# Expert output scratch: visit bound, initialisation of unvisited rows, and the end-of-visits wait

A Trainium2 kernel in raw Bass, reviewed for correctness before it was run.

## The reference

~~~python
import jax, jax.numpy as jnp
from jax import lax
import numpy as np
D_MODEL = 1024
BATCH = 1
SEQ = 1024
DEPTH = 1
MEM_LEN = 256
D_MIX = D_MODEL
GLA_WIDTH = D_MIX // 2
GLA_HEADS = 4
GLA_DV = GLA_WIDTH // GLA_HEADS
GLA_DK = GLA_DV // 2
GLA_KEY_WIDTH = GLA_HEADS * GLA_DK
GATE_RANK = 16
GATE_TAU = 16.0
CHUNK = 64
CONV_WIDTH = D_MIX - GLA_WIDTH
CONV_KERNEL = 31
IN_SIZES = (GLA_KEY_WIDTH, GLA_KEY_WIDTH, GLA_WIDTH, GLA_WIDTH, GATE_RANK, GATE_RANK, 2 * CONV_WIDTH)
IN_WIDTH = sum(IN_SIZES)
XATTN_HEADS = 4
XATTN_DH = D_MODEL // XATTN_HEADS
N_EXPERTS = 32
TOP_K = 4
D_FF_EXPERT = D_MODEL
SWIGLU_ALPHA = 1.702
SWIGLU_LIMIT = 7.0
MOE_BLOCK = 128
RMS_EPS = 1e-6
LN_EPS = 1e-5
kernel_name = "hybrid_gla_conformer_moe_encoder"
def rms_norm(x, g):
    xf = x.astype(jnp.float32)
    y = xf * lax.rsqrt(jnp.mean(xf * xf, axis=-1, keepdims=True) + RMS_EPS)
    return (y * g.astype(jnp.float32)).astype(x.dtype)
def layer_norm(x, g, b):
    xf = x.astype(jnp.float32)
    mu = jnp.mean(xf, axis=-1, keepdims=True)
    var = jnp.mean(jnp.square(xf - mu), axis=-1, keepdims=True)
    y = (xf - mu) * lax.rsqrt(var + LN_EPS)
    return (y * g.astype(jnp.float32) + b.astype(jnp.float32)).astype(x.dtype)
def gla_direction(q, k, v, log_a, strict):
    B, H, S, dk = q.shape
    dv = v.shape[-1]
    n = S // CHUNK
    qc = q.astype(jnp.float32).reshape(B, H, n, CHUNK, dk)
    kc = k.astype(jnp.float32).reshape(B, H, n, CHUNK, dk)
    vc = v.astype(jnp.float32).reshape(B, H, n, CHUNK, dv)
    bcum = jnp.cumsum(log_a.astype(jnp.float32).reshape(B, H, n, CHUNK, dk), axis=-2)
    b_last = bcum[..., -1:, :]
    idx = jnp.arange(CHUNK)
    mask = (idx[:, None] > idx[None, :]) if strict else (idx[:, None] >= idx[None, :])
    diff = bcum[..., :, None, :] - bcum[..., None, :, :]
    decay = jnp.exp(jnp.where(mask[:, :, None], diff, -jnp.inf))
    scores = jnp.einsum('bhnid,bhnjd,bhnijd->bhnij', qc, kc, decay)
    o_intra = jnp.einsum('bhnij,bhnjv->bhniv', scores, vc)
    u = jnp.einsum('bhncd,bhncv->bhndv', kc * jnp.exp(b_last - bcum), vc)
    a_chunk = jnp.exp(b_last[..., 0, :])
    def step(state, inp):
        a, uc = inp
        return a[..., None] * state + uc, state
    init = jnp.zeros((B, H, dk, dv), jnp.float32)
    _, s_in = lax.scan(step, init, (jnp.moveaxis(a_chunk, 2, 0), jnp.moveaxis(u, 2, 0)))
    s_in = jnp.moveaxis(s_in, 0, 2)
    o_inter = jnp.einsum('bhncd,bhndv->bhncv', qc * jnp.exp(bcum), s_in)
    return (o_intra + o_inter).reshape(B, H, S, dv)
def gla_group(q, k, v, r, gf, gb, w2_f, b_f, w2_b, b_b, norm_g):
    B, S, _ = q.shape
    def heads(t, d):
        return t.reshape(B, S, GLA_HEADS, d).transpose(0, 2, 1, 3)
    qh = heads(q, GLA_DK) * (GLA_DK ** -0.5)
    kh = heads(k, GLA_DK)
    vh = heads(v, GLA_DV)
    la_f = heads(jax.nn.log_sigmoid((gf @ w2_f + b_f).astype(jnp.float32)) / GATE_TAU, GLA_DK)
    la_b = heads(jax.nn.log_sigmoid((gb @ w2_b + b_b).astype(jnp.float32)) / GATE_TAU, GLA_DK)
    flip = lambda t: t[:, :, ::-1]
    o_f = gla_direction(qh, kh, vh, la_f, strict=False)
    o_b = flip(gla_direction(flip(qh), flip(kh), flip(vh), flip(la_b), strict=True))
    o = rms_norm(o_f + o_b, norm_g)
    o = o.transpose(0, 2, 1, 3).reshape(B, S, GLA_WIDTH)
    return (o * jax.nn.silu(r.astype(jnp.float32))).astype(q.dtype)
def conv_group(glu_in, conv_w, conv_b, ln_g, ln_b):
    a, g = jnp.split(glu_in, 2, axis=-1)
    u = a * jax.nn.sigmoid(g)
    pad = (CONV_KERNEL - 1) // 2
    y = lax.conv_general_dilated(
        u, conv_w[:, None, :].astype(u.dtype), window_strides=(1,), padding=[(pad, pad)],
        dimension_numbers=('NWC', 'WIO', 'NWC'), feature_group_count=CONV_WIDTH) + conv_b
    return jax.nn.silu(layer_norm(y, ln_g, ln_b))
def memory_cross_attention(h, m, wq, wk, wv, wo):
    B, S, _ = h.shape
    M = m.shape[1]
    q = (h @ wq).reshape(B, S, XATTN_HEADS, XATTN_DH)
    k = (m @ wk).reshape(B, M, XATTN_HEADS, XATTN_DH)
    v = (m @ wv).reshape(B, M, XATTN_HEADS, XATTN_DH)
    s = jnp.einsum('bqhd,bkhd->bhqk', q, k).astype(jnp.float32) * (XATTN_DH ** -0.5)
    p = jax.nn.softmax(s, axis=-1).astype(v.dtype)
    o = jnp.einsum('bhqk,bkhd->bqhd', p, v).reshape(B, S, D_MODEL)
    return o @ wo
def moe_ffn(h, router_w, router_b, w_up, b_up, w_down, b_down):
    B, S, D = h.shape
    T = B * S
    ht = h.reshape(T, D)
    logits = (ht @ router_w + router_b).astype(jnp.float32)
    top_vals, top_idx = lax.top_k(logits, TOP_K)
    gates = jax.nn.softmax(top_vals, axis=-1)
    A = T * TOP_K
    flat_e = top_idx.reshape(A)
    flat_tok = jnp.arange(A, dtype=jnp.int32) // TOP_K
    order = jnp.argsort(flat_e, stable=True)
    sorted_e = flat_e[order]
    sorted_tok = flat_tok[order]
    counts = jnp.bincount(flat_e, length=N_EXPERTS)
    padded = ((counts + MOE_BLOCK - 1) // MOE_BLOCK) * MOE_BLOCK
    starts = jnp.cumsum(counts) - counts
    pends = jnp.cumsum(padded)
    pstarts = pends - padded
    rank = jnp.arange(A, dtype=jnp.int32) - starts[sorted_e]
    dest = pstarts[sorted_e] + rank
    n_blocks = (A + N_EXPERTS * (MOE_BLOCK - 1) + MOE_BLOCK - 1) // MOE_BLOCK
    n_rows = n_blocks * MOE_BLOCK
    xs = jnp.zeros((n_rows, D), ht.dtype).at[dest].set(ht[sorted_tok])
    block_start = jnp.arange(n_blocks, dtype=pends.dtype) * MOE_BLOCK
    block_e = jnp.clip(jnp.searchsorted(pends, block_start, side='right'), 0, N_EXPERTS - 1)
    def expert_block(args):
        xb, e = args
        gu = xb @ w_up[e] + b_up[e]
        x_glu = jnp.minimum(gu[:, :D_FF_EXPERT], SWIGLU_LIMIT)
        x_lin = jnp.clip(gu[:, D_FF_EXPERT:], -SWIGLU_LIMIT, SWIGLU_LIMIT)
        hid = x_glu * jax.nn.sigmoid(SWIGLU_ALPHA * x_glu) * (x_lin + 1)
        return hid @ w_down[e] + b_down[e]
    ys = lax.map(expert_block, (xs.reshape(n_blocks, MOE_BLOCK, D), block_e)).reshape(n_rows, D)
    w_sorted = gates.reshape(A)[order].astype(ys.dtype)
    out = jax.ops.segment_sum(ys[dest] * w_sorted[:, None], sorted_tok, num_segments=T)
    return out.reshape(B, S, D).astype(h.dtype)
def setup_inputs(seed: int = 0) -> dict:
    key = jax.random.key(seed)
    ks = jax.random.split(key, 32)
    f32 = jnp.float32
    nrm = lambda k, shape, s: jax.random.normal(k, shape, f32) * s
    L = DEPTH
    return {
        "x": nrm(ks[0], (BATCH, SEQ, D_MODEL), 1.0),
        "mem": nrm(ks[1], (BATCH, MEM_LEN, D_MODEL), 1.0),
        "norm_mix_g": 1.0 + nrm(ks[2], (L, D_MODEL), 0.02),
        "w_in": nrm(ks[3], (L, D_MODEL, IN_WIDTH), D_MODEL ** -0.5),
        "gate_w2_fwd": nrm(ks[4], (L, GATE_RANK, GLA_KEY_WIDTH), GATE_RANK ** -0.5),
        "gate_b_fwd": nrm(ks[5], (L, GLA_KEY_WIDTH), 0.1),
        "gate_w2_bwd": nrm(ks[6], (L, GATE_RANK, GLA_KEY_WIDTH), GATE_RANK ** -0.5),
        "gate_b_bwd": nrm(ks[7], (L, GLA_KEY_WIDTH), 0.1),
        "gla_norm_g": 1.0 + nrm(ks[8], (L, GLA_DV), 0.02),
        "conv_w": nrm(ks[9], (L, CONV_KERNEL, CONV_WIDTH), CONV_KERNEL ** -0.5),
        "conv_b": nrm(ks[10], (L, CONV_WIDTH), 0.02),
        "conv_ln_g": 1.0 + nrm(ks[11], (L, CONV_WIDTH), 0.02),
        "conv_ln_b": nrm(ks[12], (L, CONV_WIDTH), 0.02),
        "w_out": nrm(ks[13], (L, D_MIX, D_MODEL), D_MIX ** -0.5),
        "norm_xattn_g": 1.0 + nrm(ks[14], (L, D_MODEL), 0.02),
        "norm_mem_g": 1.0 + nrm(ks[15], (L, D_MODEL), 0.02),
        "xattn_wq": nrm(ks[16], (L, D_MODEL, D_MODEL), D_MODEL ** -0.5),
        "xattn_wk": nrm(ks[17], (L, D_MODEL, D_MODEL), D_MODEL ** -0.5),
        "xattn_wv": nrm(ks[18], (L, D_MODEL, D_MODEL), D_MODEL ** -0.5),
        "xattn_wo": nrm(ks[19], (L, D_MODEL, D_MODEL), D_MODEL ** -0.5),
        "norm_ffn_g": 1.0 + nrm(ks[20], (L, D_MODEL), 0.02),
        "router_w": nrm(ks[21], (L, D_MODEL, N_EXPERTS), D_MODEL ** -0.5),
        "router_b": nrm(ks[22], (L, N_EXPERTS), 0.01),
        "exp_w_up": nrm(ks[23], (L, N_EXPERTS, D_MODEL, 2 * D_FF_EXPERT), D_MODEL ** -0.5),
        "exp_b_up": nrm(ks[24], (L, N_EXPERTS, 2 * D_FF_EXPERT), 0.02),
        "exp_w_down": nrm(ks[25], (L, N_EXPERTS, D_FF_EXPERT, D_MODEL), D_FF_EXPERT ** -0.5),
        "exp_b_down": nrm(ks[26], (L, N_EXPERTS, D_MODEL), 0.02),
        "final_norm_g": 1.0 + nrm(ks[27], (D_MODEL,), 0.02),
    }
def reference(x, mem, norm_mix_g, w_in, gate_w2_fwd, gate_b_fwd, gate_w2_bwd, gate_b_bwd,
              gla_norm_g, conv_w, conv_b, conv_ln_g, conv_ln_b, w_out, norm_xattn_g,
              norm_mem_g, xattn_wq, xattn_wk, xattn_wv, xattn_wo, norm_ffn_g, router_w,
              router_b, exp_w_up, exp_b_up, exp_w_down, exp_b_down, final_norm_g):
    splits = []
    off = 0
    for size in IN_SIZES[:-1]:
        off += size
        splits.append(off)
    for l in range(DEPTH):
        h = rms_norm(x, norm_mix_g[l])
        q, k, v, r, gf, gb, glu = jnp.split(h @ w_in[l], splits, axis=-1)
        a_out = gla_group(q, k, v, r, gf, gb, gate_w2_fwd[l], gate_b_fwd[l],
                          gate_w2_bwd[l], gate_b_bwd[l], gla_norm_g[l])
        b_out = conv_group(glu, conv_w[l], conv_b[l], conv_ln_g[l], conv_ln_b[l])
        x = x + (jnp.concatenate([a_out, b_out], axis=-1) @ w_out[l]).astype(x.dtype)
        h = rms_norm(x, norm_xattn_g[l])
        m = rms_norm(mem, norm_mem_g[l])
        x = x + memory_cross_attention(h, m, xattn_wq[l], xattn_wk[l], xattn_wv[l],
                                       xattn_wo[l]).astype(x.dtype)
        h = rms_norm(x, norm_ffn_g[l])
        x = x + moe_ffn(h, router_w[l], router_b[l], exp_w_up[l], exp_b_up[l],
                        exp_w_down[l], exp_b_down[l]).astype(x.dtype)
    return rms_norm(x, final_norm_g)
_drawn_inputs = setup_inputs
def setup_inputs(seed=0):
    import zlib
    import numpy as np
    out = dict(_drawn_inputs(seed))
    spreads = {}
    factors = {'norm_xattn_g': 4.807,
     'norm_mem_g': 3.534,
     'exp_b_up': 5.799,
     'exp_b_down': 17.812,
     'final_norm_g': 9.719,
     'norm_ffn_g': 3.727,
     'router_b': 6.42}
    for name, (base, spread) in spreads.items():
        noise = np.random.default_rng([zlib.crc32(name.encode()), seed]).standard_normal(out[name].shape)
        drawn = base * np.exp(spread * noise) if base else spread * noise
        out[name] = __import__('jax').numpy.asarray(drawn.astype(out[name].dtype))
    for name, factor in factors.items():
        out[name] = (out[name] * factor).astype(out[name].dtype)
    return out
~~~

## The kernel before

This version passed the check below.

Parts that the change does not touch are left out, as marked.

~~~python
from contextlib import ExitStack
import concourse.bass as bass
from concourse import mybir
F = mybir.dt.float32
FR = mybir.dt.float32r
BF = mybir.dt.bfloat16
I32 = mybir.dt.int32
U32 = mybir.dt.uint32
U8 = mybir.dt.uint8
ALU = mybir.AluOpType
ACT = mybir.ActivationFunctionType
X = mybir.AxisListType.X
P = 128
S = 1024
D = 1024
KT = D // P
TT = S // P
MT = 2
GH, GDV, GDK = 4, 128, 64
GK = GH * GDK
GW = GH * GDV
CW_ = 512
CT = CW_ // P
TAPS = 31
PAD = TAPS // 2
RANK = 16
TAU = 16.0
XH = 4
XDH = D // XH
E = 32
TOPK = 4
FF = 1024
ALPHA, LIMIT = 1.702, 7.0
RMS_EPS, LN_EPS = 1e-6, 1e-5
Q0, K0, V0, R0 = 0, GK, 2 * GK, 2 * GK + GW
G0 = R0 + GW
A0 = G0 + 2 * RANK
B0 = A0 + CW_
NBLK = (S * TOPK + E * (P - 1) + P - 1) // P
NB = 66
NVIS = (S * TOPK + E * (2 * P - 1)) // (2 * P) + 1
NV = NVIS + 3
RT_M, RT_GD = 9, 17
LEVELS = [64, 32, 16, 8, 4, 2, 1]
KIB = 1024
BASE = 16512
def build(nc, A):
    with ExitStack() as ctx:
        def sb(name, shape, dt, kib):
            return nc.alloc_sbuf_tensor_at(name, shape, dt, offset=BASE + int(kib * KIB))
        def sem(name):
            return ctx.enter_context(nc.semaphore(name))
        arena = ctx.enter_context(nc.sbuf_tensor("arena", [P, 212800], U8))
        assert arena is not None
        PS = ctx.enter_context(nc.psum_tensor("PS", [P, 8, 512], F))
        NR = 4
        ring = sb("ring", [P, NR, KT, 256], F, 0)
        hT = sb("hT", [P, KT, S], F, 32)
        o_gla = sb("o_gla", [P, TT, GW], F, 32)
        EX = sb("EX", [P, 2, S], F, 48)
        KQ = sb("KQ", [P, 2, S], F, 56)
        KEt = sb("KEt", [P, 4, 512], F, 48)
        SR = sb("SR", [P, TT, GW], F, 48)
# ... lines 64 to 68 left out
        UW = S + 2 * PAD
        u_pad = sb("u_pad", [P, CT, UW], F, 112)
        qxT = sb("qxT", [P, KT, S], F, 96)
        mT = sb("mT", [P, KT, MT * P], F, 112)
        sig = sb("sig", [P, S], F, 129)
        yT = sb("yT", [P, CT, S], F, 133)
        mem_tm = sb("mem_tm", [P, MT, D], F, 133)
        Bf = sb("Bf", [P, S], F, 149)
        Rb = sb("Rb", [P, S], F, 153)
        Ssc = sb("Ssc", [P, 2, TT, P], F, 157)
        ST = sb("ST", [P, 2, TT, P], F, 165)
        aT = sb("aT", [P, CT, S], F, 149)
        kx = sb("kx", [P, KT, MT * P], F, 173)
        vx = sb("vx", [P, MT, D], F, 181)
        XN = sb("XN", [P, 2, D], F, 189)
        gT = sb("gT", [2 * RANK, S], F, 189)
        pr = sb("pr", [P, 2, MT * P], F, 130)
        pT = sb("pT", [P, 2, MT, S], F, 133)
        oxT = sb("oxT", [P, KT, S], F, 32)
        ident = sb("ident", [P, P], F, 197)
        ones = sb("ones", [P, P], F, 197.5)
        before = sb("before", [P, P], F, 198)
        masks = sb("masks", [P, 7, P], U8, 198.5)
        W2 = sb("W2", [2 * RANK, 2, GK], F, 199.5)
        PV = sb("PV", [P, 64], F, 201.5)
        CWT = sb("CWT", [P, TAPS * CT], F, 201.75)
        ngb = sb("ngb", [P, GDV], F, 202.25)
        st8 = sb("st8", [P, 4, 32], F, 202.75)
        TTd = sb("TTd", [P, 2, 2, TT], F, 203.25)
        smx = sb("smx", [P, 4, 4], F, 203.4375)
        xor = sb("xor", [P, P], I32, 203.5)
        mtmp = sb("mtmp", [P, P], F, 204)
        PVr = sb("PVr", [64, P], F, 204.5)
        CWr = sb("CWr", [TAPS * CT, P], F, 205)
        pid = sb("pid", [P, 8], F, 205.5)
        iot = sb("iot", [P, P], F, 206)
        h3T = sb("h3T", [P, 2, KT, P], F, 96)
        rw = sb("rw", [P, KT, E], F, 104)
        rbb = sb("rbb", [P, E], F, 105)
        LG = sb("LG", [P, TT, E], F, 106)
        MX = sb("MX", [P, TT, 8], F, 107)
        IX = sb("IX", [P, TT, 8], U32, 107.25)
        IXf = sb("IXf", [P, TT, 8], F, 107.5)
        gsum = sb("gsum", [P, 2, TT], F, 107.75)
        OH = sb("OH", [P, TT, TOPK, E], F, 108)
        M = sb("M", [P, TT, E], F, 112)
# ... lines 115 to 117 left out
        tmpA = sb("tmpA", [P, NB * E], F, 116)
        rowhot = sb("rowhot", [P, 2, TOPK, P], F, 125)
        blkhot = sb("blkhot", [P, 2, TOPK, NB], F, 129)
        GD = sb("GD", [P, TT, E], F, 132)
        GDT = sb("GDT", [E, S], F, 133)
        bdn = sb("bdn", [E, D], F, 137)
        di = sb("di", [P, 3, TT * TOPK], I32, 141)
        df = sb("df", [P, 3, TT * TOPK], F, 141.5)
        gfb = sb("gfb", [P, D], F, 184)
        bstage = sb("bstage", [P, 2 * FF], F, 152)
        Gt = sb("Gt", [P, TT, TOPK], F, 198.5)
        rowof = sb("rowof", [P, TT * TOPK], U32, 198.75)
        TM = sb("TM", [P, NB], U32, 199)
        EB = sb("EB", [P, NV], F, 199.375)
        VT = sb("VT", [P, 3, NV], I32, 199.625)
# ... lines 133 to 136 left out
        SEL = sb("SEL", [P, P], BF, 200.75)
        vt = sb("vt", [P, 4, NV], F, 201)
        NRAW, NSPL = 6, 3
# ... lines 140 to 156 left out
        h3_dram = nc.dram_tensor("h3_scratch", (S, D), F, kind="Internal").ap()
        ys_dram = nc.dram_tensor("ys_scratch", ((NBLK + 1) * P, D), F, kind="Internal").ap()
        s_par = sem("params_loaded")
        s_const = sem("constants_built")
        s_mask = sem("masks_built")
        s_w2z = sem("w2_zeroed")
# ... lines 163 to 170 left out
        norms["m"]["loaded"] = sem("memory_loaded")
        s_mm = {k: sem(f"{k}_product") for k in ("mem", "in", "out", "q", "o")}
        s_dr = {k: sem(f"{k}_drained") for k in ("mem", "in", "out", "q", "o")}
        s_pad = sem("margins_zeroed")
        s_u = sem("glu_ready")
        s_cv = sem("conv_tap")
        s_lnp, s_lna, s_lnv = sem("ln_by_tensor"), sem("ln_by_scalar"), sem("ln_by_vector")
        s_z, s_zabs, s_zln, s_zmin, s_la, s_scan, s_tot, s_rb, s_dec = (
            sem(n) for n in ("gate_product", "gate_abs", "gate_softplus", "gate_min", "log_decay", "scanned",
                             "totals", "suffix_ready", "window_decay"))
        s_sub, s_ex, s_kq, s_gram, s_sel = (
            sem(n) for n in ("exponent_ready", "decay_ready", "decayed_kq", "gram_product", "scores_selected"))
        s_ket, s_kev, s_U, s_st, s_st0, s_op, s_oe = (
            sem(n) for n in ("k_turned", "k_token_major", "window_update", "state_ready", "state_zero", "gla_product",
                             "gla_drained"))
        s_ov, s_oa, s_at, s_ae = (sem(n) for n in ("o_norm_by_vector", "o_norm_by_scalar", "a_turned", "a_ready"))
        s_sc, s_sv, s_pe, s_pt, s_pc, s_av, s_ax = (
            sem(n) for n in ("xscores", "softmax_by_vector", "xprob", "xprob_turned", "xprob_T", "xvalue", "xout"))
        s_xre = sem("x_reloaded")
        s_out = [sem(f"out_stored{i}") for i in range(2)]
        s_rpar, s_ffg, s_h3s = sem("router_loaded"), sem("final_gain_loaded"), [sem(f"h3_stored{i}") for i in range(2)]
        s_h3e, s_lgp, s_lg, s_top, s_rt = (sem(n) for n in ("h3_turned_out", "logit_product", "logits", "top8", "routing_step"))
        s_gx, s_rk, s_rkr, s_oh, s_tm, s_gdt, s_gde, s_bd, s_bdr = (
            sem(n) for n in ("gate_exp", "rank_product", "rank_read", "row_onehot", "token_map_product",
                             "gates_turned", "gates_turned_out", "bias_down_product", "bias_down_added"))
        s_bup, s_tab, s_rmi = sem("bias_parts"), sem("tables_ready"), sem("partition_ids")
        s_raw = [sem(f"expert_chunk_loaded{i}") for i in range(NRAW)]
        s_whi, s_wlv, s_wlp, s_wmm = (sem(n) for n in ("chunk_hi", "chunk_lo_by_vector", "chunk_lo_by_pool",
                                                       "chunk_multiplied"))
        s_idx, s_xsl, s_xt, s_xhi, s_xlo = (sem(n) for n in ("index_column", "tokens_gathered", "tokens_turned",
                                                             "tokens_hi", "tokens_lo"))
        s_bsel, s_g, s_upr, s_sg, s_hid, s_ht, s_hhi, s_hlo = (
            sem(n) for n in ("bias_selector", "glu_clamped", "up_banks_read", "expert_sigmoid", "hidden", "hidden_turned", "hidden_hi", "hidden_lo"))
        s_yev, s_yst = sem("rows_drained"), sem("rows_stored")
        s_yg = [sem(f"rows_gathered{i}") for i in range(8)]
        s_ac, s_fa, s_fv, s_fo = (sem(n) for n in ("row_added", "final_by_scalar", "final_by_vector",
                                                   "final_scaled"))
# ... lines 208 to 221 left out
        GX, GM, GA, ZB, CB, LG_, LB = 0, 8, 16, 24, 28, 32, 36
        NPV = 40
# ... lines 224 to 226 left out
        UPCOL = [0, FF, 512, FF + 512]
# ... lines 228 to 232 left out
            else:
                eng.wait_ge(s_wlv, 8 * t + (c - 3) - (c - 3) // 3)
        def wait_raw(eng, t, c):
            eng.wait_ge(s_raw[chunk_slot(c, NRAW)], 32 * t + 16 * ((c - 4) // 6 + 1))
        def wait_multiplied(eng, t, c):
            eng.wait_ge(s_wmm, 12 * t + c - 3)
        block = ctx.enter_context(nc.Block())
        @block.sync
        def _(sp):
            sp.dma_start(mem_tm[:], mem_in).then_inc(norms["m"]["loaded"], 16)
            for i in range(4):
                sp.dma_start(xres[:, 2 * i:2 * i + 2, :], x_in[:, 2 * i:2 * i + 2, :]).then_inc(s_xld[i], 16)
            for g, (w, c0) in enumerate(chunks):
                if g >= NR:
                    sp.wait_ge(s_mm[used[g - NR][0]], used[g - NR][1])
                sp.dma_start(ring[:, g % NR], w[:, c0:c0 + 256].rearrange("(k p) n -> p k n", p=P)
                             ).then_inc(s_ring[g % NR], 16)
                if g == 18 + NR:
                    sp.wait_ge(s_oe, 2 * 16)
                    sp.dma_start(xres[:], x_in).then_inc(s_xre, 16)
            for t in range(TT):
                sp.wait_ge(norms["z"]["scaled"], t + 1)
                sp.dma_start(h3_dram[P * t:P * (t + 1), :], XN[:, t % 2, :]).then_inc(s_h3s[t % 2], 16)
            def load_chunk(t, c, e_up, e_dn, fresh=False):
                if not fresh:
                    wait_lo(sp, t, c - NRAW)
                if e_dn is None or c < 8:
                    j = c - 4 if e_dn is None and c >= 4 else c
                    w, e, col = w_up, e_up, UPCOL[j // 2]
                else:
                    j = c - 8
                    w, e, col = w_dn, e_dn, 512 * (j // 2)
                src = w[bass.ds(e, 1), 512 * (j % 2):512 * (j % 2 + 1), col:col + 512]
                sp.dma_start(raw[:, chunk_slot(c, NRAW)], src.rearrange("e (k p) n -> p (e k) n", p=P)
                             ).then_inc(s_raw[chunk_slot(c, NRAW)], 16)
            def expert(t):
                return sp.value_load(VT[0:1, 0, bass.ds(t, 1)], min_val=0, max_val=E - 1)
            sp.wait_ge(s_tab, 1)
            used_ = sp.value_load(usedb[0:1, 0:1], min_val=1, max_val=NVIS)
            e0, e1 = expert(0), expert(1)
            for c in range(4, 12):
                load_chunk(0, c, e0, None, fresh=c < 4 + NRAW)
            for c in range(3):
                load_chunk(1, c, e1, None)
            with sp.Fori(1, NVIS + 1) as t:
                with sp.If(t <= used_):
                    eu, ed, en = expert(t), expert(t - 1), expert(t + 1)
                    for c in range(3, 12):
                        load_chunk(t, c, eu, ed)
                    for c in range(3):
                        load_chunk(t + 1, c, en, ed)
            wait_lo(sp, used_ + 1, 1)
            wait_lo(sp, used_ + 1, 2)
            wait_lo(sp, used_ + 1, 0)
            sp.dma_start(fgb[:], A["final_norm_g"].partition_broadcast(P)).then_inc(s_ffg, 16)
            for t in range(TT):
                sp.wait_ge(s_fo, t + 1)
                sp.dma_start(out_v[:, t, :], fo[:, t % 2, :]).then_inc(s_out[t % 2], 16)
            for i in range(2):
                sp.wait_ge(s_out[i], 16 * TT // 2)
        @block.gpsimd
        def _(pool):
            nc.gpsimd.memset(ones[:], 1.0).then_inc(s_const, 1)
            nc.gpsimd.memset(W2[:], 0.0).then_inc(s_w2z, 1)
            pool.wait_ge(s_const, 1)
            nc.gpsimd.affine_select(out=ident[:], in_=ones[:], compare_op=ALU.is_equal, fill=0.0, base=0,
                                    pattern=[[-1, P]], channel_multiplier=1).then_inc(s_const, 1)
            nc.gpsimd.affine_select(out=before[:], in_=ones[:], compare_op=ALU.is_gt, fill=0.0, base=0,
                                    pattern=[[1, P]], channel_multiplier=-1).then_inc(s_const, 1)
            nc.gpsimd.iota(xor[:], pattern=[[1, P]], base=0, channel_multiplier=0).then_inc(s_const, 1)
            nc.gpsimd.iota(mtmp[:].bitcast(I32), pattern=[[0, P]], base=0, channel_multiplier=1).then_inc(s_const, 1)
            nc.gpsimd.iota(pid[:], pattern=[[P, 8]], base=0, channel_multiplier=1,
                           allow_small_or_imprecise_dtypes=True).then_inc(s_const, 1)
            nc.gpsimd.iota(iot[:], pattern=[[1, P]], base=0, channel_multiplier=0,
                           allow_small_or_imprecise_dtypes=True).then_inc(s_const, 1)
            pool.wait_ge(s_mm["mem"], 16)
            for c in range(CT):
                nc.gpsimd.memset(u_pad[:, c, 0:PAD], 0.0).then_inc(s_pad, 1)
                nc.gpsimd.memset(u_pad[:, c, PAD + S:UW], 0.0).then_inc(s_pad, 1)
            for c in range(CT):
                pool.wait_ge(s_dr["in"], 2 + 8 * (c // 2) + 4 + 2 * (c % 2 + 1))
                uc = u_pad[:, c, PAD:PAD + S]
                nc.gpsimd.tensor_tensor(uc, uc, sig[:], ALU.mult).then_inc(s_u, 1)
            pool.wait_ge(s_rt, 1)
            nc.gpsimd.iota(pmi[:], pattern=[[0, 2]], base=0, channel_multiplier=1).then_inc(s_rmi, 1)
            def index_columns(t):
                b0 = pool.value_load(VT[0:1, 1, bass.ds(t, 1)], min_val=0, max_val=NBLK - 1)
                nc.gpsimd.tensor_copy(idxc[:], TM[:, bass.ds(b0, 2)]).then_inc(s_idx, 1)
                pool.wait_ge(s_idx, t + 1)
            def gather():
                for b in range(2):
# ... lines 324 to 326 left out
            def lo_by_pool(t, c):
                pool.wait_ge(s_whi, 12 * t + c - 3)
                nc.gpsimd.tensor_tensor(wlo[:, chunk_slot(c, NSPL), :], raw[:, chunk_slot(c, NRAW), :],
                                        whi[:, chunk_slot(c, NSPL), :].bitcast(F), ALU.subtract
                                        ).then_inc(s_wlp, 1)
            pool.wait_ge(s_tab, 1)
            for i in range(2):
                pool.wait_ge(s_h3s[i], 16 * TT // 2)
            used_ = pool.value_load(usedb[0:1, 0:1], min_val=1, max_val=NVIS)
            nc.gpsimd.memset(yb[:], 0.0).then_inc(s_yst, 1)
            index_columns(0)
            gather()
            lo_by_pool(0, 6)
            pool.wait_ge(s_xt, 1)
            index_columns(1)
            gather()
            lo_by_pool(0, 9)
            pool.wait_ge(s_xt, 2)
            index_columns(2)
            lo_by_pool(1, 0)
            gather()
            with pool.Fori(1, NVIS + 1) as t:
                with pool.If(t <= used_):
                    for c in (3, 6, 9):
                        lo_by_pool(t, c)
                    pool.wait_ge(s_xt, t + 2)
                    index_columns(t + 2)
                    lo_by_pool(t + 1, 0)
                    gather()
            pool.wait_ge(s_yst, 16 * NVIS + 1)
            wait_lo(pool, used_ + 1, 0)
            wait_lo(pool, used_ + 1, 2)
            nc.gpsimd.tensor_tensor(pmod[:, 0:1], pmod[:, 0:1], pmod[:, 1:2], ALU.mult)
            for i in range(TT * TOPK):
                if i >= 8:
                    pool.wait_ge(s_ac, i - 7)
                nc.gpsimd.indirect_dma_start(yg[:, i % 8, :], None, ys_dram[0:NBLK * P, :],
                                             bass.IndirectOffsetOnAxis(ap=rowof[:, i:i + 1], axis=0)
                                             ).then_inc(s_yg[i % 8], 16)
        @block.scalar
        def _(act):
            act.wait_ge(s_w2z, 1)
            act.dma_start(W2[0:RANK, 0, :], A["gate_w2_fwd"][0]).then_inc(s_par, 16)
            act.dma_start(W2[RANK:2 * RANK, 1, :], A["gate_w2_bwd"][0]).then_inc(s_par, 16)
            for row, name, n in ((GX, "norm_mix_g", 8), (GM, "norm_mem_g", 8), (GA, "norm_xattn_g", 8),
                                 (ZB, "gate_b_fwd", 2), (ZB + 2, "gate_b_bwd", 2), (CB, "conv_b", 4),
                                 (LG_, "conv_ln_g", 4), (LB, "conv_ln_b", 4)):
                act.dma_start(PVr[row:row + n, :], A[name][0].rearrange("(k p) -> k p", p=P)).then_inc(s_par, 16)
            act.dma_start(CWr[:], A["conv_w"][0].rearrange("j (c p) -> (j c) p", p=P)).then_inc(s_par, 16)
            act.dma_start(ngb[:], A["gla_norm_g"][0].partition_broadcast(P)).then_inc(s_par, 16)
            def norm_stats(n, src, tiles):
                N = norms[n]
# ... lines 379 to 554 left out
            def tokens_hi(t):
                both = two_blocks(t)
                with act.If(both >= 1):
                    turned_hi(s_xt, t, xhi, 2, s_xhi)
                with act.Else():
                    turned_hi(s_xt, t, xhi, 1, s_xhi)
            def hidden_hi(t, both):
                with act.If(both >= 1):
                    turned_hi(s_ht, t, hhi, 2, s_hhi)
                with act.Else():
                    turned_hi(s_ht, t, hhi, 1, s_hhi)
            def expert_sigmoid(t, i, both):
# ... lines 567 to 570 left out
                with act.If(both >= 1):
                    one(2)
                with act.Else():
                    one(1)
            def drain_rows(t, i, both):
                def one(blocks):
                    wait_multiplied(act, t, 9 + 2 * i)
                    act.wait_ge(s_yst, 16 * t - 15)
                    for b in range(blocks):
                        ins = nc.scalar.copy(yb[:, b, 512 * i:512 * (i + 1)], PS[:, 2 * i + b, :])
                    ins.then_inc(s_yev, 1)
                with act.If(both >= 1):
                    one(2)
                with act.Else():
                    one(1)
            def store_rows(t):
                b0 = act.value_load(VT[0:1, 1, bass.ds(t, 1)], min_val=0, max_val=NBLK - 1)
                act.dma_start(ys_dram[bass.ds(b0 * P, 2 * P), :].rearrange("(b p) d -> p b d", p=P), yb[:]
                              ).then_inc(s_yst, 16)
            act.wait_ge(s_tab, 1)
            used_ = act.value_load(usedb[0:1, 0:1], min_val=1, max_val=NVIS)
            nc.scalar.copy(smx[:, 0, 0:1], st8[:, 0, 0:1]).then_inc(s_yev, 1)
            nc.scalar.copy(smx[:, 0, 1:2], st8[:, 0, 0:1]).then_inc(s_yev, 1)
# ... lines 594 to 606 left out
            with act.Fori(1, NVIS + 1) as t:
                with act.If(t <= used_):
                    both, both_last = two_blocks(t), two_blocks(t - 1)
                    split_hi(t, 3)
                    split_hi(t, 4)
                    expert_sigmoid(t, 0, both)
                    for c in (5, 6, 7, 8):
                        split_hi(t, c)
                    expert_sigmoid(t, 1, both)
                    split_hi(t, 9)
                    split_hi(t, 10)
                    tokens_hi(t + 1)
                    split_hi(t, 11)
                    split_hi(t + 1, 0)
                    drain_rows(t, 0, both_last)
                    split_hi(t + 1, 1)
                    drain_rows(t, 1, both_last)
                    hidden_hi(t, both)
                    split_hi(t + 1, 2)
                    act.wait_ge(s_yev, 2 * t + 2)
                    store_rows(t - 1)
                with act.Else():
                    act.wait_ge(s_yst, 16 * t - 15)
                    store_rows(t - 1)
            for t in range(TT):
                act.wait_ge(s_ac, TOPK * (t + 1))
                nc.scalar.activation(sqs[:], xres[:, t, :], ACT.Square, accum_out=st8[:, 0, t:t + 1]
                                     ).then_inc(s_fa, 1)
                act.wait_ge(s_fv, 2 * t + 1)
                nc.scalar.activation(st8[:, 2, t:t + 1], st8[:, 1, t:t + 1], ACT.Sqrt).then_inc(s_fa, 1)
        @block.vector
        def _(dve):
            dve.wait_ge(s_const, 5)
            nc.vector.tensor_tensor(xor[:], xor[:], mtmp[:].bitcast(I32), ALU.bitwise_xor).then_inc(s_mask, 1)
            for l, s in enumerate(LEVELS):
                dve.wait_ge(s_mask, 2 * l + 1)
                nc.vector.tensor_scalar(mtmp[:], xor[:], float(2 * s), None, ALU.is_lt).then_inc(s_mask, 1)
                dve.wait_ge(s_mask, 2 * l + 2)
                nc.vector.scalar_tensor_tensor(out=masks[:, l, :], in0=xor[:], scalar=float(s), in1=mtmp[:],
                                               op0=ALU.is_ge, op1=ALU.mult).then_inc(s_mask, 1)
            dve.wait_ge(s_pvt, 2)
            nc.vector.tensor_copy(PV[:, 0:NPV], PS[:, 6, 0:NPV]).then_inc(s_pvc, 1)
            nc.vector.tensor_copy(CWT[:], PS[:, 7, 0:TAPS * CT]).then_inc(s_pvc, 1)
            dve.wait_ge(s_pvc, 2)
            def norm_scale(n, src, tiles, g, dst):
                N = norms[n]
# ... lines 653 to 658 left out
                def evac(t):
                    for b in range(2):
                        dve.wait_ge(N["turned"], 2 * t + b + 1)
                        bank = 2 * (t % 4) + b
                        nc.vector.tensor_tensor(
                            dst[:, 4 * b:4 * b + 4, P * t:P * (t + 1)],
                            PS[:, bank, :].rearrange("p (k c) -> p k c", k=4),
                            PV[:, g + 4 * b:g + 4 * b + 4].unsqueeze(2).broadcast_to([P, 4, P]),
                            ALU.mult).then_inc(N["drained"], 1)
                for t in range(tiles):
# ... lines 669 to 718 left out
            for p in range(2):
# ... lines 720 to 746 left out
                dve.wait_ge(s_rb, 2 * p + 1)
                tot = lambda d: TTd[:, 0, d, :].unsqueeze(2).broadcast_to([P, TT, P])
                nc.vector.tensor_tensor(wins(Rb[:]), wins(Rb[:]), tot(1), ALU.add).then_inc(s_rb, 1)
                dve.wait_ge(s_rb, 2 * p + 2)
                def exponents(l):
                    s = LEVELS[l]
                    v3 = lambda ap: ap.rearrange("p (g h c) -> p g h c", h=2, c=s)
                    bref = v3(Bf[:])[:, :, 0, s - 1:s].broadcast_to([P, S // (2 * s), s])
                    rref = v3(Rb[:])[:, :, 1, 0:1].broadcast_to([P, S // (2 * s), s])
                    B_, R_, K_, Q_ = v3(Bf[:]), v3(Rb[:]), v3(EX[:, 0, :]), v3(EX[:, 1, :])
                    nc.vector.tensor_tensor(K_[:, :, 0, :], bref, B_[:, :, 0, :], ALU.subtract)
# ... lines 758 to 766 left out
                for l in range(7):
# ... lines 768 to 779 left out
                    for b in range(4):
                        hh, half = b // 2, b % 2
                        L = 8 * p + l + 1
# ... lines 783 to 785 left out
                        nc.vector.copy_predicated(
                            Ssc[:, hh, 4 * half:4 * half + 4, :],
                            masks[:, l:l + 1, :].broadcast_to([P, 4, P]),
                            PS[:, 4 * (L % 2) + b, :].rearrange("p (w c) -> p w c", w=4)).then_inc(s_sel, 1)
                dve.wait_ge(s_ex, 9 * p + 8)
# ... lines 791 to 825 left out
            nc.vector.reciprocal(st8[:, 3, :], st8[:, 2, :]).then_inc(s_ov, 1)
            dve.wait_ge(s_ov, 4)
            nc.vector.tensor_tensor(og, og, st8[:, 3, :].unsqueeze(2).broadcast_to([P, 32, P]), ALU.mult
                                    ).then_inc(s_ov, 1)
            dve.wait_ge(s_ov, 5)
            nc.vector.tensor_tensor(og, og, ngb[:].unsqueeze(1).broadcast_to([P, 32, P]), ALU.mult
                                    ).then_inc(s_ov, 1)
            dve.wait_ge(s_oa, 2)
            nc.vector.tensor_tensor(rg, rg, sg, ALU.mult).then_inc(s_ov, 1)
            dve.wait_ge(s_ov, 7)
            nc.vector.tensor_tensor(og, og, rg, ALU.mult).then_inc(s_ov, 1)
            def add_residual(seg):
                for c in range(4):
                    for t in range(TT):
                        n = TT * c + t
                        dve.wait_ge(s_mm[seg], n + 1)
                        xs = xres[:, t, 256 * c:256 * (c + 1)]
                        nc.vector.tensor_tensor(xs, xs, bank_groups(n, 256), ALU.add).then_inc(s_dr[seg], 1)
            dve.wait_ge(s_xre, 16)
            add_residual("out")
            norm_scale("y", xres, TT, GA, hT)
            for h in range(XH):
                for t in range(TT):
                    n = TT * h + t
                    dve.wait_ge(s_sc, n + 1)
                    if n >= 4:
                        dve.wait_ge(s_sv, 4 * (n - 3))
                    m = smx[:, n % 4, :]
                    nc.vector.reduce_max(m[:, 0:1], PS[:, n % 2, 0:256], X).then_inc(s_sv, 1)
                    dve.wait_ge(s_sv, 4 * n + 1)
                    nc.vector.tensor_scalar(m[:, 1:2], m[:, 0:1], -(XDH ** -0.5), None, ALU.mult).then_inc(s_sv, 1)
                    dve.wait_ge(s_pe, n + 1)
                    nc.vector.reciprocal(m[:, 3:4], m[:, 2:3]).then_inc(s_sv, 1)
                    dve.wait_ge(s_sv, 4 * n + 3)
                    nc.vector.tensor_scalar(pr[:, n % 2, :], pr[:, n % 2, :], m[:, 3:4], None,
                                            ALU.mult).then_inc(s_sv, 1)
            add_residual("o")
            N = norms["z"]
# ... lines 864 to 893 left out
            step(nc.vector.tensor_copy(IXf[:], IX[:]))
            step(nc.vector.tensor_tensor(Gt[:], MX[:, :, 0:TOPK], MX[:, :, 0:1].broadcast_to([P, TT, TOPK]),
                                         ALU.subtract))
            for k in range(TOPK):
                step(nc.vector.tensor_tensor(OH[:, :, k, :], iot[:, 0:E].unsqueeze(1).broadcast_to([P, TT, E]),
                                             IXf[:, :, k:k + 1].broadcast_to([P, TT, E]), ALU.is_equal))
            step(nc.vector.tensor_tensor(M[:], OH[:, :, 0, :], OH[:, :, 1, :], ALU.add))
            step(nc.vector.tensor_tensor(M[:], M[:], OH[:, :, 2, :], ALU.add))
# ... lines 902 to 905 left out
            step(nc.vector.reciprocal(gsum[:, 1, :], gsum[:, 0, :]))
            step(nc.vector.tensor_tensor(Gt[:], Gt[:], gsum[:, 1, :].unsqueeze(2).broadcast_to([P, TT, TOPK]),
                                         ALU.mult))
            tA = tmpA[:, 0:TT * TOPK * E].rearrange("p (t k e) -> p t k e", t=TT, k=TOPK)
            for k in range(TOPK):
                step(nc.vector.tensor_tensor(tA[:, :, k, :], OH[:, :, k, :],
                                             Gt[:, :, k:k + 1].broadcast_to([P, TT, E]), ALU.mult))
            step(nc.vector.tensor_reduce(GD[:], tA.rearrange("p t k e -> p t e k"), X, ALU.add))
            assert rt == RT_GD
# ... lines 915 to 931 left out
            step(nc.vector.tensor_tensor(slot0[:], PS[:, 6, 0:TT * E].rearrange("p (t e) -> p t e", e=E),
                                         pst.unsqueeze(1).broadcast_to([P, TT, E]), ALU.add))
            for k in range(TOPK):
                step(nc.vector.tensor_tensor(tA[:, :, k, :], OH[:, :, k, :], slot0[:], ALU.mult))
            step(nc.vector.tensor_reduce(df[:, 0, :], tA.rearrange("p t k e -> p (t k) e"), X, ALU.add))
# ... lines 937 to 941 left out
            for t in range(TT):
                ks = slice(TOPK * t, TOPK * (t + 1))
                if t >= 2:
                    dve.wait_ge(s_tm, t - 1)
                nc.vector.tensor_tensor(rowhot[:, t % 2], iot[:].unsqueeze(1).broadcast_to([P, TOPK, P]),
                                        df[:, 2, ks].unsqueeze(2).broadcast_to([P, TOPK, P]),
                                        ALU.is_equal).then_inc(s_oh, 1)
                nc.vector.tensor_tensor(blkhot[:, t % 2], iot[:, 0:NB].unsqueeze(1).broadcast_to([P, TOPK, NB]),
                                        df[:, 1, ks].unsqueeze(2).broadcast_to([P, TOPK, NB]),
                                        ALU.is_equal).then_inc(s_oh, 1)
                dve.wait_ge(s_oh, 3 * t + 2)
# ... lines 953 to 955 left out
            visit = iot[:, 0:NV]
            over_v = lambda ap: ap.unsqueeze(1).broadcast_to([P, NV, E])
            over_e = lambda ap: ap.unsqueeze(2).broadcast_to([P, NV, E])
            ve, vb, vp, v2 = (vt[:, i, :] for i in range(4))
            step(nc.vector.tensor_tensor(tB, over_v(vend), over_e(visit), ALU.is_le))
# ... lines 961 to 967 left out
            step(nc.vector.scalar_tensor_tensor(out=v2, in0=vb, scalar=1.0, in1=vp, op0=ALU.add, op1=ALU.is_lt))
            step(nc.vector.tensor_scalar(vb, vb, float(NBLK - 1), None, ALU.min))
            step(nc.vector.tensor_copy(VT[:, 0:2, :], vt[:, 0:2, :]))
            step(nc.vector.tensor_copy(VT[:, 2, :], v2))
# ... lines 972 to 1012 left out
            def tokens_lo(t):
                both = two_blocks(t)
                with dve.If(both >= 1):
                    turned_lo(t, s_xhi, xhi, xlo, 2, s_xlo)
                with dve.Else():
                    turned_lo(t, s_xhi, xhi, xlo, 1, s_xlo)
            def hidden_lo(t, both):
                with dve.If(both >= 1):
                    turned_lo(t, s_hhi, hhi, hlo, 2, s_hlo)
                with dve.Else():
                    turned_lo(t, s_hhi, hhi, hlo, 1, s_hlo)
            def clamp_glu(t, c, i, both, first=False):
# ... lines 1025 to 1031 left out
                with dve.If(both >= 1):
                    one(2)
                with dve.Else():
                    one(1)
            def hidden(t, c, i, both):
# ... lines 1037 to 1053 left out
                with dve.If(both >= 1):
                    one(2)
                with dve.Else():
                    one(1)
            used_ = dve.value_load(usedb[0:1, 0:1], min_val=1, max_val=NVIS)
            bias_selector(0)
            nc.vector.memset(glu[:, 1, 0:1], 0.0)
# ... lines 1061 to 1075 left out
            hidden_lo(0, both0)
            with dve.Fori(1, NVIS + 1) as t:
                with dve.If(t <= used_):
                    both = two_blocks(t)
                    lo_by_vector(t, 4)
# ... lines 1081 to 1108 left out
            for t in range(TT):
                for k in range(TOPK):
                    i = TOPK * t + k
                    dve.wait_ge(s_yg[i % 8], 16 * (i // 8 + 1))
                    if k:
# ... lines 1114 to 1122 left out
        def _(pe):
            pe.wait_ge(s_const, 2)
            pe.wait_ge(s_par, 12 * 16)
            pe.transpose(PS[:, 6, 0:NPV], PVr[0:NPV, :], ident[0:NPV, 0:NPV]).then_inc(s_pvt, 1)
            pe.transpose(PS[:, 7, 0:TAPS * CT], CWr[:], ident[0:TAPS * CT, 0:TAPS * CT]).then_inc(s_pvt, 1)
            pe.wait_ge(s_pvc, 2)
            def norm_turn(n, tiles):
                N = norms[n]
# ... lines 1131 to 1150 left out
            def chunk_T(seg, src, fts=2, width=512):
                nonlocal g, n
                arrived()
                halves = src.shape[2] // width
                for ft in range(fts):
                    for th in range(halves):
# ... lines 1157 to 1196 left out
            for p in range(2):
# ... lines 1198 to 1203 left out
                for l in range(8):
                    L = 8 * p + l
# ... lines 1206 to 1214 left out
                    K_, Q_ = (kT[:, p, :], qT[:, p, :]) if l == 0 else (KQ[:, 0, :], KQ[:, 1, :])
# ... lines 1216 to 1346 left out
            for t in range(TT):
                pe.wait_ge(s_oh, 3 * (t + 1))
                for k in range(TOPK):
                    ins = pe.matmul(PS[:, 4, 0:NB], rowhot[:, t % 2, k, :], blkhot[:, t % 2, k, :],
                                    start=(t == 0 and k == 0), stop=(t == TT - 1 and k == TOPK - 1))
                ins.then_inc(s_tm, 1)
            pe.wait_ge(s_gde, 2)
# ... lines 1354 to 1369 left out
            def turn_tokens(t, both):
                pe.wait_ge(s_xsl, 32 * (t + 1))
                with pe.If(both >= 1):
                    turn(xs, 2, s_xt)
                with pe.Else():
                    turn(xs, 1, s_xt)
            def turn_hidden(t, both):
                pe.wait_ge(s_hid, 4 * t + 4)
                pe.wait_ge(s_xlo, t + 2)
                with pe.If(both >= 1):
                    turn(hid, 2, s_ht)
                with pe.Else():
                    turn(hid, 1, s_ht)
            def products(i, blocks, hi, lo, k0, slot, start, stop):
# ... lines 1384 to 1444 left out
_INS = ["x", "mem", "norm_mix_g", "w_in", "gate_w2_fwd", "gate_b_fwd", "gate_w2_bwd", "gate_b_bwd",
# ... lines 1446 to 1448 left out
def kernel(**inputs):
# ... lines 1450 to 1454 left out
    for name in _INS:
        a = np.ascontiguousarray(inputs[name])
        arrays["in_" + name] = a
        aps[name] = nc.dram_tensor("in_" + name, a.shape, mybir.dt.from_np(a.dtype), kind="ExternalInput").ap()
    aps["out"] = nc.dram_tensor("out_y", (1, S, D), F, kind="ExternalOutput").ap()
# ... lines 1460 to 1463 left out
~~~

## The change

The visit loop used to run one trip beyond the largest possible visit count, and every unused trip stored a stale pair of blocks so that the whole row scratch had been written before the gathers. The new version writes the scratch rows that visits may never reach with one early broadcast DMA from two constant tiles, hidden behind the mixing phase. The loop bound then drops to the true maximum, the scalar engine skips unused trips, and the gathers wait only for the stores that really happen.

~~~diff
--- before.py
+++ after.py
@@ -37,9 +37,9 @@
 A0 = G0 + 2 * RANK
 B0 = A0 + CW_
 NBLK = (S * TOPK + E * (P - 1) + P - 1) // P
 NB = 66
-NVIS = (S * TOPK + E * (2 * P - 1)) // (2 * P) + 1
+NVIS = (S * TOPK + E * (2 * P - 1)) // (2 * P)
 NV = NVIS + 3
 RT_M, RT_GD = 9, 17
 LEVELS = [64, 32, 16, 8, 4, 2, 1]
 KIB = 1024
@@ -86,8 +86,9 @@
         pT = sb("pT", [P, 2, MT, S], F, 133)
         oxT = sb("oxT", [P, KT, S], F, 32)
         ident = sb("ident", [P, P], F, 197)
         ones = sb("ones", [P, P], F, 197.5)
+        fill = sb("fill", [P, 2 * P], F, 197)
         before = sb("before", [P, P], F, 198)
         masks = sb("masks", [P, 7, P], U8, 198.5)
         W2 = sb("W2", [2 * RANK, 2, GK], F, 199.5)
         PV = sb("PV", [P, 64], F, 201.5)
@@ -185,9 +186,9 @@
                              "gla_drained"))
         s_ov, s_oa, s_at, s_ae = (sem(n) for n in ("o_norm_by_vector", "o_norm_by_scalar", "a_turned", "a_ready"))
         s_sc, s_sv, s_pe, s_pt, s_pc, s_av, s_ax = (
             sem(n) for n in ("xscores", "softmax_by_vector", "xprob", "xprob_turned", "xprob_T", "xvalue", "xout"))
-        s_xre = sem("x_reloaded")
+        s_xre = sem("x_reloaded_and_rows_filled")
         s_out = [sem(f"out_stored{i}") for i in range(2)]
         s_rpar, s_ffg, s_h3s = sem("router_loaded"), sem("final_gain_loaded"), [sem(f"h3_stored{i}") for i in range(2)]
         s_h3e, s_lgp, s_lg, s_top, s_rt = (sem(n) for n in ("h3_turned_out", "logit_product", "logits", "top8", "routing_step"))
         s_gx, s_rk, s_rkr, s_oh, s_tm, s_gdt, s_gde, s_bd, s_bdr = (
@@ -247,8 +248,13 @@
                     sp.wait_ge(s_mm[used[g - NR][0]], used[g - NR][1])
                 sp.dma_start(ring[:, g % NR], w[:, c0:c0 + 256].rearrange("(k p) n -> p k n", p=P)
                              ).then_inc(s_ring[g % NR], 16)
                 if g == 18 + NR:
+                    sp.wait_ge(s_const, 2)
+                    fresh_rows = ys_dram[S * TOPK:(NBLK + 1) * P, :].rearrange("(p b) (r c) -> p (b r) c", p=P,
+                                                                               c=2 * P)
+                    sp.dma_start(fresh_rows, fill[:].unsqueeze(1).broadcast_to(
+                        [P, fresh_rows.shape[1], 2 * P])).then_inc(s_xre, 16)
                     sp.wait_ge(s_oe, 2 * 16)
                     sp.dma_start(xres[:], x_in).then_inc(s_xre, 16)
             for t in range(TT):
                 sp.wait_ge(norms["z"]["scaled"], t + 1)
@@ -352,9 +358,9 @@
                     pool.wait_ge(s_xt, t + 2)
                     index_columns(t + 2)
                     lo_by_pool(t + 1, 0)
                     gather()
-            pool.wait_ge(s_yst, 16 * NVIS + 1)
+            pool.wait_ge(s_yst, 16 * used_ + 1)
             wait_lo(pool, used_ + 1, 0)
             wait_lo(pool, used_ + 1, 2)
             nc.gpsimd.tensor_tensor(pmod[:, 0:1], pmod[:, 0:1], pmod[:, 1:2], ALU.mult)
             for i in range(TT * TOPK):
@@ -624,11 +630,8 @@
                     hidden_hi(t, both)
                     split_hi(t + 1, 2)
                     act.wait_ge(s_yev, 2 * t + 2)
                     store_rows(t - 1)
-                with act.Else():
-                    act.wait_ge(s_yst, 16 * t - 15)
-                    store_rows(t - 1)
             for t in range(TT):
                 act.wait_ge(s_ac, TOPK * (t + 1))
                 nc.scalar.activation(sqs[:], xres[:, t, :], ACT.Square, accum_out=st8[:, 0, t:t + 1]
                                      ).then_inc(s_fa, 1)
@@ -840,9 +843,9 @@
                         n = TT * c + t
                         dve.wait_ge(s_mm[seg], n + 1)
                         xs = xres[:, t, 256 * c:256 * (c + 1)]
                         nc.vector.tensor_tensor(xs, xs, bank_groups(n, 256), ALU.add).then_inc(s_dr[seg], 1)
-            dve.wait_ge(s_xre, 16)
+            dve.wait_ge(s_xre, 32)
             add_residual("out")
             norm_scale("y", xres, TT, GA, hT)
             for h in range(XH):
                 for t in range(TT):
~~~

## The check

The check is the build for the chip, then a run in the instruction-level simulator with its race detector on. The run must end, and the outputs must be finite and agree with the reference within bounds. The ways it can end:

A. it passes
B. a data race: two accesses to the same memory (SBUF, PSUM or DRAM) that nothing orders, a PSUM bank conflict among them
C. a semaphore race: a wait that different increments can meet, or an increment or clear that is not ordered with a wait and can change what the wait sees
D. deadlock or hang: instructions wait on each other for ever, whether the build finds the cycle, the simulator stops, or the run times out
E. NaN or inf turns up in an output or on the way
F. wrong values: finite, but they differ from the reference by more than the check allows
G. a read of memory that was never written or still holds another tile's data, or an access out of bounds
H. the build refuses the kernel: no space, an operand or instruction that the hardware rules do not allow, or a check of the builder such as low-precision accumulation
I. the chip stops the program with an error

## The review, before the run

**Visit bound.** An expert with n tokens takes ceil(n/256) visits. The sum is at most floor((4096 + 32·255)/256) = floor(47.875) = 47, so the new `NVIS` of 47 is exact. Trips t = 1..used_ drain visit t−1, so `Fori(1, NVIS + 1)` reaches the last drain even at used_ = 47. The furthest table read is `index_columns(t + 2)` at 49, and `NV = NVIS + 3` = 50 holds it. `value_load(..., max_val=NVIS)` stays true. The tables sized by `NV` only shrink.

**Why the extra visit existed.** If block starts for unused visits keep advancing by two, 48 visits are what it takes to reach block 64 in the worst case: blocks ≥ 2·used − 32. That was a coverage device, and the fill now replaces it. The address code for unused visits is among the omitted lines, but the new version no longer stores through it.

**Coverage of `ys_dram`.** NBLK = 8287//128 = 64, so the scratch has 65·128 = 8320 rows. Real visits cover blocks from 0 without gaps, and ceil-to-128 counts sum to at least 32 blocks, so rows 0..4095 are always stored. The fill writes rows 4096..8319. The gathers read `ys_dram[0:NBLK*P, :]`, so no row in that range stays unwritten.

**Fill shapes.** 4224 rows = 128·33, and 1024 = 4·256. In `"(p b) (r c) -> p (b r) c"`, b has stride 1024 and r has stride 256 with count 4, so they merge to 132 steps of 256. The source broadcast is [128, 132, 256], which matches. Both sides have 128 outermost. About 8·132 + 1 = 1057 descriptors fall to each engine, far below the 65,535 limit in the Trainium skill's "DMA: Bandwidth & Descriptors". A repeated source is permitted, and each destination element is named once.

**Source of the fill.** `fill` at 197 KiB spans 1 KiB: exactly `ident` (197) and `ones` (197.5), ending where `before` starts. The pool writes `ones` (count 1), waits, then writes `ident` (count 2). `sp.wait_ge(s_const, 2)` covers both and is the same wait PE already uses for `ident`. All values are finite.

**Fill against later stores.** Both can write rows from 4096 up. The fill adds 16 to `s_xre`, the reload adds 16, and `dve.wait_ge(s_xre, 32)` needs the full sum, so partial increments of the two DMAs cannot satisfy it early. DVE then does the residual adds, routing and tables before `s_tab`. ACT stores and Pool gathers start after `s_tab`, so both are ordered after the fill. The only waiter on `s_xre` shown is DVE, and it was updated.

**`s_yst` counts.** The increments are the pool's memset (1) and one store per trip t = 1..used_ (16 each), a total of 16·used_ + 1. The new wait asks for exactly that. `drain_rows` waits for 16t − 15, which is one memset plus t − 1 stores, as before. The pool has `used_` loaded, and runtime wait values are already used in `wait_lo(pool, used_ + 1, 0)`.

**Reuse after the loop.** The removed `Else` only waited on `s_yst` and stored `yb` again. It ordered nothing on PE or DVE. The last real store still follows `hidden_hi`, the chunk splits and the `s_yev` wait. The two `wait_lo` calls before the gathers remain. Dropping the branch removes time but no ordering edge. Stale second blocks in `yb` are finite, since `yb` is zeroed first, and the next visit, where there is one, overwrites their rows in `ys_dram` in order; after the last visit no gather reads them.

**Deadlock.** SP gains one wait on `s_const`, met at start-up. No new cycle appears, since `s_oe` does not depend on the fill.

**Numerics.** Gathered rows are real destinations, so fill values never reach the output.

**Least trusted place.** The new fill DMA deserves the least trust. It is about 17 MB in some 16,900 runs of 1 KiB, and an unseen builder limit on descriptors per DMA could refuse it. A hidden tenant of the `ones` slot would be the next suspicion.

Chances: A 80%, B 5%, C 2%, D 3%, E 1%, F 2%, G 2%, H 4%, I 1%.

Forecast: A.

## The result

The version read memory that it had not written, or went out of bounds.

~~~text
RuntimeError: Attempt to read data for sbuf tensor fill_81 (id: 39) accessed memory that's potentially conflicting with
  - ident_79 (line 50, 
~~~

## The repair

A later version passed the same check. Against the failing version:

~~~diff
--- before.py
+++ after.py
@@ -81,19 +81,18 @@
         kx = sb("kx", [P, KT, MT * P], F, 173)
         vx = sb("vx", [P, MT, D], F, 181)
         XN = sb("XN", [P, 2, D], F, 189)
         gT = sb("gT", [2 * RANK, S], F, 189)
         pr = sb("pr", [P, 2, MT * P], F, 130)
         pT = sb("pT", [P, 2, MT, S], F, 133)
         oxT = sb("oxT", [P, KT, S], F, 32)
         ident = sb("ident", [P, P], F, 197)
         ones = sb("ones", [P, P], F, 197.5)
-        fill = sb("fill", [P, 2 * P], F, 197)
         before = sb("before", [P, P], F, 198)
         masks = sb("masks", [P, 7, P], U8, 198.5)
         W2 = sb("W2", [2 * RANK, 2, GK], F, 199.5)
         PV = sb("PV", [P, 64], F, 201.5)
         CWT = sb("CWT", [P, TAPS * CT], F, 201.75)
         ngb = sb("ngb", [P, GDV], F, 202.25)
         st8 = sb("st8", [P, 4, 32], F, 202.75)
         TTd = sb("TTd", [P, 2, 2, TT], F, 203.25)
         smx = sb("smx", [P, 4, 4], F, 203.4375)
@@ -243,23 +242,22 @@
             sp.dma_start(mem_tm[:], mem_in).then_inc(norms["m"]["loaded"], 16)
             for i in range(4):
                 sp.dma_start(xres[:, 2 * i:2 * i + 2, :], x_in[:, 2 * i:2 * i + 2, :]).then_inc(s_xld[i], 16)
             for g, (w, c0) in enumerate(chunks):
                 if g >= NR:
                     sp.wait_ge(s_mm[used[g - NR][0]], used[g - NR][1])
                 sp.dma_start(ring[:, g % NR], w[:, c0:c0 + 256].rearrange("(k p) n -> p k n", p=P)
                              ).then_inc(s_ring[g % NR], 16)
                 if g == 18 + NR:
-                    sp.wait_ge(s_const, 2)
-                    fresh_rows = ys_dram[S * TOPK:(NBLK + 1) * P, :].rearrange("(p b) (r c) -> p (b r) c", p=P,
-                                                                               c=2 * P)
-                    sp.dma_start(fresh_rows, fill[:].unsqueeze(1).broadcast_to(
-                        [P, fresh_rows.shape[1], 2 * P])).then_inc(s_xre, 16)
+                    sp.wait_ge(s_const, 1)
+                    fresh_rows = ys_dram[S * TOPK:(NBLK + 1) * P, :].rearrange("(p b) (r c) -> p (b r) c", p=P, c=P)
+                    sp.dma_start(fresh_rows, ones[:].unsqueeze(1).broadcast_to(
+                        [P, fresh_rows.shape[1], P])).then_inc(s_xre, 16)
                     sp.wait_ge(s_oe, 2 * 16)
                     sp.dma_start(xres[:], x_in).then_inc(s_xre, 16)
             for t in range(TT):
                 sp.wait_ge(norms["z"]["scaled"], t + 1)
                 sp.dma_start(h3_dram[P * t:P * (t + 1), :], XN[:, t % 2, :]).then_inc(s_h3s[t % 2], 16)
             def load_chunk(t, c, e_up, e_dn, fresh=False):
                 if not fresh:
                     wait_lo(sp, t, c - NRAW)
                 if e_dn is None or c < 8:
~~~

## Which parts matter

Each of these was run through the same check:

- only the part of the repair at lines 252 to 256 (from `sp.wait_ge(s_const, 2)`) of the failing version: passed the check

## Why

The fault lies in two added lines taken together. The first is the allocation `fill = sb("fill", [P, 2 * P], F, 197)`. The second is the DMA that reads it: `sp.dma_start(fresh_rows, fill[:].unsqueeze(1).broadcast_to(`.

`fill` is 256 fp32 wide, which is 1024 bytes per partition from 197 KiB up to 198 KiB. `ident` is 128 fp32 at 197 KiB and `ones` is 128 fp32 at 197.5 KiB, so `fill` lies exactly over both. In the lines printed, the tensor `fill` is named on two lines, allocated on one and read on the other (`fill=0.0` in `affine_select` is a keyword). No instruction there writes it.

The events run as follows:

1. The pool engine's `nc.gpsimd.memset(ones[:], 1.0)` writes the upper half through the name `ones`.
2. The `affine_select(out=ident[:], ...)` writes the lower half through the name `ident`, and the constant count reaches 2.
3. At `g == 18 + NR`, which is g = 22, the sync engine passes `sp.wait_ge(s_const, 2)` and issues the fill DMA with `fill` as its source.
4. The simulator keeps account of which tensor the bytes belong to. It finds the read made for `fill` on bytes that belong to another tensor and refuses it: "Attempt to read data for sbuf tensor fill_81 (id: 39) accessed memory that's potentially conflicting with" and then "ident_79".

So the bytes were written and the read was ordered after the writes, but the tensor named in the read was never written itself. Case G here means the second half of its wording, a read of bytes that still hold another tensor's data.

The overlap alone is not the fault. The kernel overlays many tensors. `Gt` shares 198.5 KiB with `masks`, for example, and a vector step writes `Gt` before anything shown reads it. `fill` is an overlay that is only read.

The part of the repair that cures it is the block that changes the DMA source to `ones[:]`. With `c=P` the destination becomes 33·8 = 264 steps of 128 elements per partition. That is 33,792 elements, the same 33 rows of 1024 as before, so the same rows are filled. The source is now read through the name under which the pool wrote it.

The run of that block alone passed. Deleting the `fill` allocation is therefore tidying, since an overlay that nothing accesses does no harm.

The block also lowers the wait from 2 to 1. This follows from the new source: `ones` is complete at count 1. A count of 2 would cover it too, so the lower wait should not be what cures the failure (not run separately).

The repair makes the read legitimate under the rule; it does not hide an access from the check. The filled rows now hold ones in place of an identity row beside ones. Either content is finite.

The evidence leaves some points open. The message is cut off after `ident_79`, so whether it goes on to name `ones` is not shown. The exact bookkeeping of the simulator is inferred from the message and from the runs.

## On a chip

Probably only the checker objects. By the code, both halves of `fill` hold finite constants, and `sp.wait_ge(s_const, 2)` orders the DMA after both pool writes, so a chip would copy those bytes into the scratch rows. This rests on the code alone; no chip run is shown.

## The review in hindsight

The step that went wrong is under "Source of the fill": "`fill` at 197 KiB spans 1 KiB: exactly `ident` (197) and `ones` (197.5), ending where `before` starts." The review then checked that the pool's writes come first and concluded "All values are finite."

It found the overlap and treated it as settled once contents and order were right. It assumed, without checking, that bytes written through `ident` and `ones` may be read through a third tensor name. The check keeps account by tensor, and that step was never put to it.

A search of the printed lines for the tensor `fill` would have shown it. There is one allocation and one use as a DMA source, and no instruction has it as output. Comparing it with `Gt` over `masks`, where the newcomer is written first, would have marked `fill` as the odd one.

The review did name the fill DMA as the least trusted place, but for its number of descriptors, and its second suspicion was "A hidden tenant of the `ones` slot". G received 2%. The visit bound, the row coverage, the semaphore counts and the fill shapes were worked out soundly. The repaired version keeps that design and passes, with a narrower column split.

## What to carry to other kernels

When a change adds a tensor at a fixed offset over live tensors, list its writers and its readers by name. Here the simulator refused an overlay that was read but not written through its own name, although by the code the bytes beneath were initialised and the read was ordered after their writes. Read such data through the tensor that was written, and broadcast that one. An overlapping allocation that nothing accesses passed the check, so look at the accesses and not only at the address map.
